# A change to a kernel

A Trainium2 kernel in raw Bass. Each change is traced through the code before it is run; then its result is given, and at the end why.

## The inputs

From the reference program:

~~~python
D_MODEL = 1024
BATCH = 1
SEQ = 512
DEPTH = 1
GRID_W = 64
CTX_LEN = 256
NORM_EPS = 1e-6
N_MOD = 6
MLA_HEADS = 8
MLA_NOPE = 64
MLA_ROPE = 32
MLA_V = 64
MLA_Q_LORA = 256
MLA_KV_LORA = 128
ROPE_BASE = 10000.0
Q_BLOCK = 128
S5_WIDTH = 512
S5_GROUP = 16
S5_GROUPS = S5_WIDTH // S5_GROUP
S5_STATE = 64
S5_DT_MIN = 0.001
S5_DT_MAX = 0.1
HY_WIDTH = 512
HY_ORDER = 2
HY_BANDS = 16
HY_POS_DIM = 1 + 2 * HY_BANDS
HY_FILTER_HIDDEN = 64
HY_FILTER_OUT = HY_ORDER * 2 * HY_WIDTH
HY_DECAY_TARGET = 1e-2
HY_DECAY_SHORT = 0.3
HY_DECAY_LONG = 1.5
HY_DECAY_SHIFT = 0.05
N_BRANCH = 3
D_FF = -(-8 * D_MODEL // (3 * 256)) * 256
OFF_CQ = 0
OFF_CKV = OFF_CQ + MLA_Q_LORA
OFF_KR = OFF_CKV + MLA_KV_LORA
OFF_S5 = OFF_KR + MLA_ROPE
OFF_HY = OFF_S5 + S5_WIDTH
OFF_GATE = OFF_HY + 3 * HY_WIDTH
IN_WIDTH = OFF_GATE + N_BRANCH * D_MODEL
kernel_name = "hybrid_mla_s5_hyena_prefix_dit"
~~~

The reference program's inputs, by name, type and shape:

~~~text
x: float32 [1, 512, 1024]
c: float32 [1, 1024]
ctx: float32 [1, 256, 1024]
c_ctx: float32 [1024]
ada_w: float32 [1, 1024, 6144]
ada_b: float32 [1, 6144]
norm_mix: float32 [1, 1024]
w_in: float32 [1, 1024, 5536]
mla_q_norm: float32 [1, 256]
mla_w_uq: float32 [1, 256, 768]
mla_kv_norm: float32 [1, 128]
mla_w_ukv: float32 [1, 128, 1024]
s5_lam_re: float32 [1, 2, 32, 64]
s5_lam_im: float32 [1, 2, 32, 64]
s5_log_dt: float32 [1, 2, 32]
s5_b_re: float32 [1, 2, 32, 64, 16]
s5_b_im: float32 [1, 2, 32, 64, 16]
s5_c_re: float32 [1, 2, 32, 16, 64]
s5_c_im: float32 [1, 2, 32, 16, 64]
s5_d: float32 [1, 512]
s5_w_glu: float32 [1, 512, 512]
hy_conv_w: float32 [1, 3, 1536]
hy_conv_b: float32 [1, 1536]
hy_f_w1: float32 [1, 33, 64]
hy_f_b1: float32 [1, 64]
hy_f_w2: float32 [1, 64, 64]
hy_f_b2: float32 [1, 64]
hy_f_w3: float32 [1, 64, 2048]
hy_f_freq: float32 [1, 64]
hy_bias: float32 [1, 2, 512]
w_branch_mla: float32 [1, 512, 1024]
w_branch_s5: float32 [1, 512, 1024]
w_branch_hy: float32 [1, 512, 1024]
w_out: float32 [1, 1024, 1024]
norm_ffn: float32 [1, 1024]
ffn_w_gu: float32 [1, 1024, 5632]
ffn_w_down: float32 [1, 2816, 1024]
final_norm: float32 [1024]
~~~

## The kernel

This version passes the check below. Parts that the changes do not touch are left out, as marked.

~~~python
from contextlib import ExitStack
import concourse.bass as bass
from concourse import mybir
F32 = mybir.dt.float32
F32R = mybir.dt.float32r
ACT = mybir.ActivationFunctionType
ALU = mybir.AluOpType
AX = mybir.AxisListType
P = 128
D = 1024
KD = D // P
T = 512
TT = T // P
TC = 256
TTC = TC // P
EPS = 1e-6
HEADS, NOPE, ROPE, VD = 8, 64, 32, 64
QK = NOPE + ROPE
QL, KVL = 256, 128
KEYS = T + TC
KT = KEYS // P
# ... lines 22 to 25 left out
NCX, NCC = T // L, TC // L
NCH = NCX + NCC
# ... lines 28 to 39 left out
C_ID, C_EYE16, C_GS, C_ALT, C_E9, C_K = 0, 128, 144, 148, 276, 285
C_N = C_K + NCH
# ... lines 42 to 51 left out
NHYP = 4
def build(nc, a, scratch, out):
    base = (nc.sbuf_base + 31) // 32 * 32
    ctx = ExitStack()
    with ctx:
        def sem(name):
            return ctx.enter_context(nc.semaphore(name))
        class Region:
            def __init__(self, start, end):
                self.at, self.end = start, end
            def __call__(self, name, shape, dt=F32):
                n = 4
                for s in shape[1:]:
                    n *= s
                n = (n + 31) // 32 * 32
                t = nc.alloc_sbuf_tensor_at(name, shape, dt, offset=base + self.at)
                self.at += n
                assert self.at <= self.end, (name, self.at, self.end)
                return t
        PS = ctx.enter_context(nc.psum_tensor("PS", [P, 8 * 512], F32))
        def bank(b, n=512, o=0):
            return PS[:, 512 * b + o:512 * b + o + n]
        K = 1024
        r = Region(0, 14 * K)
        cst = r("cst", [P, C_N])
        ident = cst[:, C_ID:C_ID + P]
        vc1 = r("vc1", [P, VROWS])
        vc2 = r("vc2", [P, 36])
        vc3 = r("vc3", [64, 3])
# ... lines 81 to 86 left out
        altr = r("altr", [P, P], F32R)
        alt_row = r("alt_row", [1, T], F32R)
        tmp = [r(f"tmp{i}", [P, T]) for i in range(3)]
# ... lines 90 to 102 left out
        Z = 94 * K
# ... lines 104 to 107 left out
        o_hi = r("o_hi", [P, TT, T], F32R)
        o_lo = r("o_lo", [P, TT, T], F32R)
# ... lines 110 to 116 left out
        xt = r("xt", [P, TT + TTC, D])
# ... lines 118 to 125 left out
        qtok = r("qtok", [P, TT, HEADS, QK])
        kvT_hi = r("kvT_hi", [P, KEYS], F32R)
        kvT_lo = r("kvT_lo", [P, KEYS], F32R)
        krtok = r("krtok", [P, KT, ROPE])
        b_at = r.at
        r = Region(c_at, Z + 97 * K)
        rope = r("rope", [P, TT, 2, 16])
# ... lines 133 to 139 stand in the diff
        kT_hi = r("kT_hi", [QK, KEYS], F32R)
        kT_lo = r("kT_lo", [QK, KEYS], F32R)
        qT_hi = r("qT_hi", [QK, T], F32R)
        qT_lo = r("qT_lo", [QK, T], F32R)
        v_hi = r("v_hi", [P, KT, 2, VD], F32R)
# ... lines 145 to 155 left out
        merged = r("merged", [P, KD, T])
# ... lines 157 to 205 left out
        e_hi = r("e_hi", [P, TT, T], F32R)
        e_lo = r("e_lo", [P, TT, T], F32R)
# ... lines 208 to 214 left out
        hid2 = r("hid2", [64, T])
# ... lines 216 to 226 left out
        hid1 = r("hid1", [64, T])
        harg = r("harg", [64, T])
        hrnd = r("hrnd", [64, T])
        zpos = r("zpos", [33, T])
        w12 = r("w12", [64, 2, 64])
        r = Region(Z + 16 * K, Z + 104 * K)
        act_hi = r("act_hi", [P, FT, T], F32R)
        act_lo = r("act_lo", [P, FT, T], F32R)
# ... lines 235 to 240 stand in the diff
        sqk = [r(f"sqk{i}", [P, T]) for i in range(2)]
# ... lines 242 to 244 left out
        bank_free = [sem(f"bank_free{b}") for b in range(8)]
# ... lines 246 to 248 left out
        s_phase = sem("phase")
        s_act, s_dve, s_dvx = sem("act_chain"), sem("dve_chain"), sem("dve_for_others")
        ld = {n: sem("in_" + n) for n in ("small", "x", "ctx", "rope", "uch", "kfilt", "kread", "s5", "ytok",
                                          "hyp", "w3", "win", "hyb", "x2", "fnorm", "out")}
        mm = {n: sem("pe_" + n) for n in ("vec", "ada", "xT", "s5in", "uT", "proj", "nT", "q", "att", "merge",
                                          "s5", "glu", "hy", "out", "norm", "up", "down", "end")}
        s = {n: sem("s_" + n) for n in (
            "silu", "vc", "s5a", "sq", "var", "sqrt", "xh", "htmp", "hth", "htl", "mod", "us", "zn", "ntmp", "nth", "ntl",
# ... lines 257 to 263 stand in the diff
            chunks.append((src, kt, n, kind, dest))
# ... lines 265 to 314 left out
        ends = {}
        taken = {}
        counts = {}
        def close(ins, which, name):
            counts[which] = counts.get(which, 0) + 1
            ins.then_inc(mm[which], 1)
            ends[name] = (mm[which], counts[which])
        def wait(eng, at):
            eng.wait_ge(at[0], at[1])
        block = ctx.enter_context(nc.Block())
        @block.tensor
        def _(pe):
            nxt = [0]
            def open_(b, name):
                if uses[b]:
                    pe.wait_ge(bank_free[b], uses[b])
                uses[b] += 1
                taken[name] = (bank_free[b], uses[b])
# ... lines 333 to 354 left out
            def phase_end(k):
                pe.drain().then_inc(s_phase, 1)
                pe.wait_ge(s_phase, 3 * k)
# ... lines 358 to 385 left out
                    ada_turned(g - 1, 1, g == 1)
# ... lines 387 to 408 stand in the diff
                    for k in range(2):
                        ins = mm3(bank(t), tokens(t, 2 * i + k), (w[0][:, k, :], w[1][:, k, :]),
# ... lines 411 to 418 stand in the diff
                for t in range(KT):
# ... lines 420 to 500 left out
            for h in range(HEADS):
# ... lines 502 to 528 left out
                if h % 2 == 0:
# ... lines 530 to 536 stand in the diff
                    for part in range(2):
                        for hf in range(2):
                            b = 4 + 2 * part + hf
                            open_(b, ("ct", part, hf))
                            for i in range(4):
                                ins = pe.transpose(bank(b, P, i * P)[0:ST], cld[:, part, 4 * hf + i, :], ident)
                            close(ins, "s5", ("ct", part, hf))
                elif step == 2:
                    pe.wait_ge(s["s5row"], 1)
                    open_(0, "s5row")
# ... lines 547 to 553 stand in the diff
                    open_(b, ("gate", j, m))
                    for k in range(KD):
                        ins = mm3(bank(b), (w[0][:, k, :], w[1][:, k, :]), (h_hi[:, k, :], h_lo[:, k, :]),
                                  k == 0, k == KD - 1)
                    close(ins, "merge", ("gate", j, m))
# ... lines 559 to 564 stand in the diff
                    close(ins, "merge", ("branch", j, m))
# ... lines 566 to 573 stand in the diff
                pe.wait_ge(ld["kread"], 16 * L * (q + 1))
                pe.wait_ge(s["Hs"], 2 * (q + 1))
# ... lines 576 to 632 left out
            pe.wait_ge(ld["ytok"], 16 * TT * 4)
# ... lines 634 to 639 left out
            for m in range(4):
# ... lines 641 to 643 left out
                for k in range(4):
                    ins = mm3(bank(b), (w[0][:, k, :], w[1][:, k, :]), (yg_hi[:, k, :], yg_lo[:, k, :]),
# ... lines 646 to 664 stand in the diff
                      "hy", ("f", it, t))
# ... lines 666 to 707 left out
            for it, (half, o) in enumerate(CONVS):
# ... lines 709 to 745 left out
                else:
                    for i in range(2):
# ... lines 748 to 754 left out
                                False, False)
# ... lines 756 to 766 stand in the diff
                for t in range(TT):
                    ins = pe.transpose(bank(b, P, t * P), x2t[:, t, k * P:(k + 1) * P], ident)
                close(ins, "out", ("x2T", k))
            def square_sum(k):
                if k == 0:
                    open_(4, "ss")
                pe.wait_ge(s["sq2"], k + 1)
                ins = pe.matmul(bank(4), onesq[:, :], sqk[k % 2][:, :], start=(k == 0), stop=(k == KD - 1))
                close(ins, "norm", ("ssk", k))
            for m in range(KD):
                c, w = chunk()
# ... lines 778 to 783 stand in the diff
                ends[("chunk", c)] = ends[("wo", m)]
                if m:
# ... lines 786 to 799 stand in the diff
                    ends[("chunk", c)] = ends[("gu", f, u)]
# ... lines 801 to 818 left out
        def _(act):
            chain = [0]
            settled = [True]
            def after():
                if not settled[0]:
                    act.drain()
                settled[0] = False
                return act
            at = [0]
            def link(ins):
                chain[0] += 1
                ins.then_inc(s_act, 1)
                act.wait_ge(s_act, chain[0])
                settled[0] = True
# ... lines 833 to 848 left out
            def phase_end(k):
                act.drain().then_inc(s_phase, 1)
                act.wait_ge(s_phase, 3 * k)
            def copy(o, i):
                return after().activation(o, i, ACT.Copy)
# ... lines 854 to 891 left out
            for i in range(8):
# ... lines 893 to 897 left out
                copy(U[:, gs, 0:NCC], src[:, :, NCX:NCH])
                copy(U[:, gs, NCC + NCX:P], src[:, :, NCX:NCH]).then_inc(bank_free[b], 1)
            phase_end(1)
            split_to(26)
            for i in range(4):
# ... lines 903 to 908 stand in the diff
                wait(act, ends[("kr", part)])
                copy(kT_hi[NOPE:QK, k0:k0 + n], bank(part, n)[0:ROPE]).then_inc(s["aqk"], 1)
            def head_in(h):
                wait(act, ends[("qT", h)])
                copy(qT_hi[:, :], bank(0)[0:QK]).then_inc(s["aqk"], 1)
                for part, (k0, n) in enumerate(((0, T), (T, TC))):
                    wait(act, ends[("k", h, part)])
                    copy(kT_hi[0:NOPE, k0:k0 + n], bank(1 + part, n)[0:NOPE]).then_inc(s["aqk"], 1)
            def weighted(h):
                rows = slice(64 * (h % 2), 64 * (h % 2) + 64)
                act.wait_ge(s["oatt"], h + 1)
                copy(o_hi[rows, h // 2, :], tmp[2][rows, :]).then_inc(s["oth"], 1)
            head_in(0)
            for h in range(HEADS):
# ... lines 923 to 936 left out
                for kt in range(KT):
                    wait(act, ends[("pT", h, kt)])
                    o = pTa_hi[:, kt, :] if kt < 4 else pTb_hi[:, kt - 4, :]
                    copy(o, bank((4, 6, 0)[kt % 3])).then_inc(s["pTh"], 1)
# ... lines 941 to 943 left out
                copy(tmp[1][:, :], bank(1)).then_inc(bank_free[1], 1)
                if h % 2 == 0:
                    for b, t0, t1 in ((1, 0, 4), (2, 4, KT)):
                        wait(act, ends[("v", h // 2, b)])
# ... lines 948 to 954 stand in the diff
                    after().activation(dt2[:, :], dt2[:, :], ACT.Exp).then_inc(s["s5c"], 1)
                elif step == 1:
                    for part, dst in enumerate((ctr, cti)):
                        for hf in range(2):
                            b = 4 + 2 * part + hf
                            wait(act, ends[("ct", part, hf)])
# ... lines 961 to 967 left out
                    link(after().activation(row[:, 7, :], row[:, 9, :], ACT.Sin))
                    after().activation(row[:, 5, :], row[:, 5, :], ACT.Sin).then_inc(s["s5c"], 1)
                elif step == 4:
                    act.wait_ge(s["s5a"], 2)
# ... lines 972 to 977 stand in the diff
                    wait(act, ends[("gate", j, m)])
                    if m >= 2:
                        wait(act, taken[("branch", j, m - 2)])
                    after().activation(tmp[m % 2][:, :], bank(2 * (m % 4)), ACT.Sigmoid).then_inc(bank_free[2 * (m % 4)], 1)
                    if between:
                        between(m)
            merge(0, 27, s5_setup)
            phase_end(4)
            def trig(q):
                act.wait_ge(s["angle"], q + 1)
                if q >= 2:
                    act.wait_ge(s["Hs"], 2 * (q - 1))
                after().activation(tsin2[q % 2][:, :, :], ang_s[:, :, :], ACT.Sin)
                after().activation(tcos2[q % 2][:, :, :], ang_c[:, :, :], ACT.Sin).then_inc(s["trig"], 1)
            def s5_out(q, half):
                wait(act, ends[("Y", q, half)])
                if half == 0 and q:
                    act.wait_ge(ld["ytok"], 16 * TT * q)
# ... lines 996 to 1006 left out
            for q in range(4):
# ... lines 1008 to 1021 left out
                for st in range(L):
                    act.dma_start(Mt[GC * st:GC * (st + 1), :, :],
                                  scratch[q].rearrange("(g m) c -> m g c", m=GC)[:, :, (7 - st) * GC:(15 - st) * GC])\
                        .then_inc(ld["kread"], 16)
# ... lines 1026 to 1029 left out
            for k in range(4):
# ... lines 1031 to 1033 left out
                copy(yg_hi[:, k, :], yg[:, k, :]).then_inc(s["gth"], 1)
            split_to(78)
            for m in range(4):
                wait(act, ends[("glu", m)])
# ... lines 1038 to 1049 stand in the diff
                copy(ybuf[it][0][:, t, :], tmp[t % 2][:, :]).then_inc(s["hsh"], 1)
            def filter_out(it, j):
# ... lines 1052 to 1080 left out
            for it, (half, o) in enumerate(CONVS):
# ... lines 1082 to 1088 left out
                for j in range(4):
                    act.wait_ge(s["yt"], 4 * it + j + 1)
                    copy(y_hi[:, j, :], tmp[j % 2][:, :]).then_inc(s["yth"], 1)
                if it < 3:
                    filter_out(it + 1, 0)
                if o == 0:
                    for t in range(TT):
                        act.wait_ge(s["ut"], TT * half + t + 1)
                        copy(u_hi[half][:, t, :], tmp[t % 2][:, 0:HC]).then_inc(s["uth"], 1)
                else:
# ... lines 1099 to 1110 stand in the diff
                wait(act, taken[("wo", m)])
                if m >= 2:
                    wait(act, ends[("ssk", m - 2)])
                after().activation(sqk[m % 2][:, :], xT[:, m, :], ACT.Square).then_inc(s["sq2"], 1)
            act.wait_ge(s["vf"], 1)
            after().activation(srow[:, :], vrow[:, :], ACT.Sqrt).then_inc(s["sf"], 1)
# ... lines 1117 to 1128 stand in the diff
            for m in range(KD):
                split_to(179 + 4 * m + 6)
                if m:
                    wait(act, ends[("yo", m - 1)])
                    copy(ytok[:, :, (m - 1) * P:m * P], bank(4 + (m - 1) % 4).rearrange("p (t c) -> p t c", t=TT))\
                        .then_inc(bank_free[4 + (m - 1) % 4], 1)
            wait(act, ends[("yo", KD - 1)])
            copy(ytok[:, :, D - P:D], bank(7).rearrange("p (t c) -> p t c", t=TT)).then_inc(bank_free[7], 1)
# ... lines 1137 to 1139 left out
            act.drain().then_inc(s["sq"], 1)
# ... lines 1141 to 1143 left out
        def _(dve):
            chain = [0]
            settled = [True]
            def after():
                if not settled[0]:
                    dve.drain()
                settled[0] = False
                return dve
            at = [0]
            def link(ins):
                chain[0] += 1
                ins.then_inc(s_dve, 1)
                dve.wait_ge(s_dve, chain[0])
                settled[0] = True
            def tt(o, x, y, op):
                return after().tensor_tensor(o, x, y, op)
            def low(o, x, hi_):
                return after().tensor_tensor(o, x, hi_.bitcast(F32), ALU.subtract)
# ... lines 1162 to 1172 left out
            def phase_end(k):
                dve.drain().then_inc(s_phase, 1)
                dve.wait_ge(s_phase, 3 * k)
# ... lines 1176 to 1181 left out
            def reduce_angle(v, n):
                link(after().tensor_scalar(n, v, INV_2PI, ROUND, ALU.mult, ALU.add))
                link(after().tensor_scalar(n, n, ROUND, None, ALU.subtract))
                link(after().scalar_tensor_tensor(v, n, -TWO_PI_HI, v, ALU.mult, ALU.add))
                link(after().scalar_tensor_tensor(v, n, -TWO_PI_LO, v, ALU.mult, ALU.add))
                link(after().tensor_scalar(v, v, PI, -PI, ALU.min, ALU.max))
# ... lines 1188 to 1197 left out
                after().tensor_scalar(xt[:, t, :], xt[:, t, :], rs[:, 0, 5, t:t + 1], None, ALU.mult).then_inc(s["xh"], 1)
# ... lines 1199 to 1209 left out
            def low_h(j):
# ... lines 1211 to 1213 left out
                low((hc_lo if x else h_lo)[:, k, :], tmp[j % 2][:, 0:n], (hc_hi if x else h_hi)[:, k, :])\
                    .then_inc(s["htl"], 1)
# ... lines 1216 to 1222 stand in the diff
                wait(dve, taken[("xT", k, x)])
                dve.drain().then_inc(s["htmp"], 1)
# ... lines 1225 to 1228 left out
            for t in range(KT):
                dve.wait_ge(s["sq"], t + 2)
                o = 0 if t < TT else 256
                after().tensor_copy(ztok[:, t, o:416], bank(t, 416 - o, o)).then_inc(bank_free[t], 1)
# ... lines 1233 to 1245 left out
            def low_n(i):
# ... lines 1247 to 1249 left out
                low(o, tmp[i % 2][:, 0:TC if i == 3 else T], hi_).then_inc(s["ntl"], 1)
            for i in range(4):
# ... lines 1252 to 1256 left out
                wait(dve, taken[("nT", i)])
                dve.drain().then_inc(s["ntmp"], 1)
# ... lines 1259 to 1293 stand in the diff
            for part, (k0, n) in enumerate(((0, T), (T, TC))):
                dve.wait_ge(s["aqk"], part + 1)
                low(kT_lo[NOPE:QK, k0:k0 + n], bank(part, n)[0:ROPE], kT_hi[NOPE:QK, k0:k0 + n])\
                    .then_inc(bank_free[part], 1)
            def head_in(h):
                dve.wait_ge(s["aqk"], 3 + 3 * h)
                low(qT_lo[:, :], bank(0)[0:QK], qT_hi[:, :]).then_inc(bank_free[0], 1)
# ... lines 1301 to 1316 left out
            for h in range(HEADS):
# ... lines 1318 to 1330 left out
                for kt in range(KT):
                    if kt == 3 and h:
                        weighted_low(h - 1)
                    dve.wait_ge(s["pTh"], KT * h + kt + 1)
                    hi_, lo_ = (pTa_hi, pTa_lo) if kt < 4 else (pTb_hi, pTb_lo)
                    b = (4, 6, 0)[kt % 3]
                    low(lo_[:, kt % 4, :], bank(b), hi_[:, kt % 4, :]).then_inc(bank_free[b], 1)
                if h % 2 == 0:
                    for i, (b, t0, t1) in enumerate(((1, 0, 4), (2, 4, KT))):
                        dve.wait_ge(s["av"], h + i + 1)
                        low(v_lo[:, t0:t1, :, 0:VD], bank(b, (t1 - t0) * P).rearrange("p (k g v) -> p k g v", g=2, v=VD),
# ... lines 1342 to 1348 stand in the diff
                e9 = cst[:, C_E9:C_E9 + 9].unsqueeze(1).to_broadcast([P, NPD, 9])
# ... lines 1350 to 1353 left out
                if step == 0:
                    dve.wait_ge(ld["s5"], 16 * NS5)
# ... lines 1356 to 1392 left out
                elif step == 4:
# ... lines 1394 to 1404 left out
                    link(tt(bbr[:, :, :], w1_, w2_, ALU.subtract))
# ... lines 1406 to 1411 stand in the diff
                    b = 2 * (m % 4)
                    wait(dve, ends[("branch", j, m)])
                    wait(dve, taken[("gate", j, m)])
                    if j == 0:
                        tt(merged[:, m, :], bank(b + 1), tmp[m % 2][:, :], ALU.mult).then_inc(bank_free[b + 1], 1)
                    else:
                        tt(tmp[2][:, :], bank(b + 1), tmp[m % 2][:, :], ALU.mult).then_inc(bank_free[b + 1], 1)
                        wait(dve, taken[("branch", j, m)])
                        link(tt(merged[:, m, :], merged[:, m, :], tmp[2][:, :], ALU.add))
                    if between:
                        between(m)
            merge(0, 27, s5_setup)
            phase_end(4)
            def angles(q):
                kb = cst[:, C_K:C_K + NCH].unsqueeze(1).to_broadcast([P, 4, NCH])
                n = t5w[:, 0:8 * NCH]
                A, B = (x[:, :, :].rearrange("p a c -> p (a c)") for x in (ang_s, ang_c))
                if q:
# ... lines 1430 to 1437 left out
                dve.drain().then_inc(s["angle"], 1)
            angles(0)
            for q in range(4):
                tsin, tcos = tsin2[q % 2], tcos2[q % 2]
                for d in range(2):
# ... lines 1443 to 1450 left out
                    x0, x1 = (t[:, 0:512].rearrange("p (a e n) -> p a e n", a=4, e=8) for t in t5)
# ... lines 1452 to 1472 left out
                for d in range(2):
# ... lines 1474 to 1480 left out
                    x0, x1 = (t[:, 0:4 * NCH].rearrange("p (a c) -> p a c", a=4) for t in t5)
# ... lines 1482 to 1491 left out
                for d in range(2):
# ... lines 1493 to 1501 left out
                    x0, x1 = (t[:, 0:4 * NCX].rearrange("p (a c) -> p a c", a=4) for t in t5)
# ... lines 1503 to 1521 left out
            for k in range(4):
                dve.wait_ge(s["gth"], k + 1)
                low(yg_lo[:, k, :], yg[:, k, :], yg_hi[:, k, :]).then_inc(s["gtl"], 1)
            split_to(78)
            for m in range(4):
                wait(dve, taken[("glu", m)])
# ... lines 1528 to 1546 stand in the diff
                wait(dve, ends[("f", it, t)])
                dve.wait_ge(ld["win"], 16 * (n + 1))
# ... lines 1549 to 1553 left out
                if t == 0:
                    dve.wait_ge(ld["hyb"], 16 * (it + 1))
# ... lines 1556 to 1584 left out
            for it, (half, o) in enumerate(CONVS):
# ... lines 1586 to 1618 left out
                if o == 0:
# ... lines 1620 to 1622 left out
                    for t in range(TT):
# ... lines 1624 to 1627 left out
                        dve.drain().then_inc(s["ut"], 1)
# ... lines 1629 to 1631 left out
                else:
                    for i in range(2):
# ... lines 1634 to 1636 left out
                        dve.drain().then_inc(s["oun"], 1)
# ... lines 1638 to 1649 stand in the diff
                wait(dve, taken[("x2T", m)])
                after().scalar_tensor_tensor(xT[:, m, :], bank(m % 4), modx[:, 16 + m:17 + m], xT[:, m, :],
# ... lines 1652 to 1655 left out
            dve.drain().then_inc(s["vf"], 1)
            dve.wait_ge(s["sf"], 1)
            refine(vrow[:, :], srow[:, :], sqk[0][:, :], sqk[1][:, :], srow[:, :])
            def low_h2(k):
                dve.wait_ge(s["h2h"], k + 1)
                low(h_lo[:, k, :], tmp[k % 2][:, :], h_hi[:, k, :]).then_inc(s["h2l"], 1)
            for k in range(KD):
                link(tt(tmp[k % 2][:, :], xT[:, k, :], srow[:, :], ALU.mult))
                after().tensor_scalar(tmp[k % 2][:, :], tmp[k % 2][:, :], affn[:, k:k + 1], modx[:, 24 + k:25 + k],
                                  ALU.mult, ALU.add).then_inc(s["h2t"], 1)
# ... lines 1666 to 1672 stand in the diff
                wait(dve, taken[("gu", f, 0)])
                b = (2 * f + 1) % 8
                tt(tmp[f % 3][:, :], bank(b), tmp[f % 3][:, :], ALU.mult).then_inc(bank_free[b], 1)
                dve.wait_ge(s["ath"], f + 1)
                low(act_lo[:, f, :], tmp[f % 3][:, :], act_hi[:, f, :]).then_inc(s["atl"], 1)
# ... lines 1678 to 1684 left out
            dve.drain().then_inc(s["var"], 1)
            dve.wait_ge(s["sqrt"], 3)
            refine(rs[:, 2, 1, 0:TT], rs[:, 2, 2, 0:TT], rs[:, 2, 3, 0:TT], rs[:, 2, 4, 0:TT], rs[:, 2, 5, 0:TT])
            dve.wait_ge(ld["fnorm"], 16)
# ... lines 1689 to 1692 left out
        def _(pool):
            def product(o, x, y, op=ALU.mult):
                pool.drain()
                return pool.tensor_tensor(o, x, y, op)
            pool.wait_ge(s_phase, 12)
            pool.memset(bdr[:, :, :], 0.0)
            pool.memset(bdi[:, :, :], 0.0)
            for q in range(4):
                clr, cli = clr2[q % 2], cli2[q % 2]
                if q:
                    wait(pool, ends[("K", q - 1)])
                for d in range(2):
                    gl, ds = slice(16 * d + 4 * q, 16 * d + 4 * q + 4), slice(4 * d, 4 * d + 4)
                    for dst, src in ((bdr, bbr), (bdi, bbi)):
                        pool.drain()
# ... lines 1708 to 1711 left out
                for d in range(2):
# ... lines 1713 to 1719 left out
                    x0, x1 = (t[:, :, :, :] for t in t5g)
# ... lines 1721 to 1728 left out
        def _(sp):
            at = [0]
            def load(o, i, which, n=16):
                sp.dma_start(o, i).then_inc(ld[which], 16)
            def ring_to(c1):
                while at[0] <= min(c1, len(chunks) - 1):
                    c = at[0]
                    at[0] += 1
                    src, kt, n, kind, dest = chunks[c]
                    i = c % RING
                    if c >= RING:
                        p = c - RING
                        if chunks[p][3] == "plain":
                            wait(sp, ends[("chunk", p)])
                        else:
                            sp.wait_ge(s_lo, nth_split[p] + 1)
                    sp.dma_start(raw[i][:, 0:kt * n].rearrange("p (k n) -> p k n", k=kt), src).then_inc(raw_in[i], 16)
# ... lines 1746 to 1756 left out
            for t in range(KT):
                wait(sp, taken[("us", t)])
                load(uch[16 * t:16 * t + 16, :, :], us[:, t, :], "uch")
            wait(sp, ends[("us", KT - 1)])
# ... lines 1761 to 1767 stand in the diff
            for part, name in enumerate(("s5_b_re", "s5_b_im")):
# ... lines 1769 to 1780 stand in the diff
                    wait(sp, ends[("f", it - 1, TT - 1)])
                    sp.wait_ge(s["hs"], TT * (it - 1) + 1)
                load(w3[:, :, :], a["hy_f_w3"].rearrange("h (o d c) -> h o d c", o=2, d=2)[:, o, :, hs], "w3")
                load(hyb[:, :], a["hy_bias"][o:o + 1, hs], "hyb")
                for t in range(TT):
                    n = TT * it + t
                    if n:
                        sp.wait_ge(s["hs"], n)
                    load(win[:, :, :], a["window"][t * P:(t + 1) * P].rearrange("p (o d c) -> p o d c", o=2, d=2)
                         [:, o, :, hs], "win")
                    if n == 0:
# ... lines 1792 to 1799 stand in the diff
            load(fnorm[:, :], a["final_norm"].rearrange("(r n) -> r n", r=1).to_broadcast([P, D]), "fnorm")
            for t in range(TT):
                sp.wait_ge(s["fin"], t + 1)
                load(out[t * P:(t + 1) * P, :], ytok[:, t, :], "out")
            sp.wait_ge(ld["out"], 16 * TT)
def _constants():
# ... lines 1806 to 1820 left out
    zpos = np.concatenate([t, np.cos(bands * w), -np.sin(bands * w)], axis=-1).T
# ... lines 1822 to 1825 left out
    rope = np.stack([np.cos(ang2), np.sin(ang2)], axis=1)
    alt = np.where(n % 2, -1.0, 1.0)[None, :]
# ... lines 1828 to 1860 left out
~~~

## The check

Each version is built for the chip and then run in the instruction-level simulator with its race detector on. The run must end, and the outputs must be finite and agree with the reference within bounds. A version can fail by a data race, a semaphore race, a deadlock, NaN or inf, wrong values, a read of memory that it has not written, or a refusal by the build. The simulator fills memory that was never written with NaN and refuses most reads of bytes that still belong to an earlier tile.

## Change 1, to the kernel above

~~~diff
--- before.py
+++ after.py
@@ -133,7 +133,6 @@
         ztok = r("ztok", [P, KT, 416])
         qnT_hi = r("qnT_hi", [P, 2, T], F32R)
         qnT_lo = r("qnT_lo", [P, 2, T], F32R)
-        rt = r("rt", [P, 4, HEADS, 16])
         sq1 = r("sq1", [P, 256])
         r = Region(b_at, Z + 81 * K)
         prob = r("prob", [P, TT, KEYS])
@@ -235,6 +234,7 @@
         r = Region(Z + 16 * K, Z + 104 * K)
         m_hi = r("m_hi", [P, KD, T], F32R)
         m_lo = r("m_lo", [P, KD, T], F32R)
+        r = Region(Z + 64 * K, Z + 104 * K)
         x2t = r("x2t", [P, TT, D])
         xT = merged
         r = Region(Z + 104 * K, ZEND)
@@ -257,7 +257,7 @@
             "qrope", "krope", "av", "rc", "diag", "oatt", "aqk", "exp", "max", "pTh", "oun", "oth", "otl", "sig", "s5row", "s5col",
             "s5c", "angle", "trig", "mag", "bb", "pm", "cl", "K2", "WTd", "rot", "Hs", "Yq", "gelu", "gtmp", "gth", "gtl",
             "hya", "hys", "hid", "zc", "zt", "cv", "hs", "hsh", "hsl", "yt", "yth", "ytl", "ut", "uth", "utl",
-            "alt", "gsc", "nyq", "mh", "ml", "x1", "sq2", "vf", "sf", "h2t", "h2h", "h2l", "silf", "at", "ath",
+            "alt", "mg", "gsc", "nyq", "mh", "ml", "x1", "sq2", "vf", "sf", "h2t", "h2h", "h2l", "silf", "at", "ath",
             "atl", "x3", "yo", "fin")}
         chunks = []
         def add(src, kt, n, kind="split", dest=None):
@@ -387,22 +387,21 @@
             ada_turned(3, 1, False)
             taken["ada0"] = taken[("adaT", 0)]
             ends["ada0"] = ends[("adaT", 3)]
-            pe.wait_ge(s["xh"], TT + TTC)
-            for k in range(KD):
-                open_(2 + k % 3, ("xT", k, 0))
-                for t in range(TT):
-                    ins = pe.transpose(bank(2 + k % 3, P, t * P), xt[:, t, k * P:(k + 1) * P], ident)
-                close(ins, "xT", ("xT", k, 0))
-                open_(5 + k % 3, ("xT", k, 1))
-                for t in range(TTC):
-                    ins = pe.transpose(bank(5 + k % 3, P, t * P), xt[:, TT + t, k * P:(k + 1) * P], ident)
-                close(ins, "xT", ("xT", k, 1))
+            def turned(k):
+                for b, t0, t1 in ((6, 0, TT), (7, TT, KT)):
+                    open_(b, ("xT", k, b - 6))
+                    for t in range(t0, t1):
+                        ins = pe.transpose(bank(b, P, (t - t0) * P), xt[:, t, k * P:(k + 1) * P], ident)
+                    close(ins, "xT", ("xT", k, b - 6))
             def tokens(t, k):
                 hi_, lo_, o = (h_hi, h_lo, t) if t < TT else (hc_hi, hc_lo, t - TT)
                 return hi_[:, k, o * P:(o + 1) * P], lo_[:, k, o * P:(o + 1) * P]
-            pe.wait_ge(s["htl"], 2 * KD)
+            pe.wait_ge(s["xh"], TT + TTC)
+            for k in range(3):
+                turned(k)
             for i in range(4):
                 c, w = chunk()
+                pe.wait_ge(s["htl"], 4 * (i + 1))
                 for t in range(KT):
                     if i == 0:
                         open_(t, ("us", t))
@@ -411,8 +410,12 @@
                                   i == 0 and k == 0, i == 3 and k == 1)
                     if i == 3:
                         close(ins, "s5in", ("us", t))
+                    if t == 2 and 2 * i + 3 < KD:
+                        turned(2 * i + 3)
                 if i < 3:
                     close(ins, "s5in", ("chunk", c))
+                if 2 * i + 4 < KD:
+                    turned(2 * i + 4)
             ends[("chunk", c)] = ends[("us", KT - 1)]
             for i in range(4):
                 c, w = chunk()
@@ -530,7 +533,15 @@
                     values(h // 2)
             weighted(HEADS - 1)
             ends[("chunk", c)] = ends[("v", HEADS // 2 - 1, 2)]
-            phase_end(3)
+            def hyena_setup(step):
+                if step in (1, 4):
+                    if step == 1:
+                        pe.wait_ge(ld["hyp"], 16 * NHYP)
+                    else:
+                        pe.wait_ge(s["hid"], 1)
+                    open_(0, ("hid", step // 4))
+                    w, x = (w12[0:33, 0, :], zpos) if step == 1 else (w12[:, 1, :], hid1)
+                    close(pe.matmul(bank(0)[0:64], w, x[:, :], start=True, stop=True), "hy", ("hid", step // 4))
             def s5_setup(step):
                 if step == 0:
                     pe.wait_ge(ld["s5"], 16 * NS5)
@@ -547,7 +558,7 @@
                     for i in range(4):
                         ins = pe.transpose(bank(0, NPD, i * NPD), row[:, 8 + i, :], cst[0:NPD, C_ID:C_ID + NPD])
                     close(ins, "s5", "s5row")
-            def merge(j, x, between=None):
+            def merge(j, x, ready, between=None):
                 for m in range(KD):
                     b = 2 * (m % 4)
                     c, w = chunk()
@@ -559,6 +570,8 @@
                     ends[("chunk", c)] = ends[("gate", j, m)]
                     c, w = chunk()
                     open_(b + 1, ("branch", j, m))
+                    if m == 0:
+                        pe.wait_ge(s["otl"], ready)
                     for k in range(4):
                         ins = mm3(bank(b + 1), (w[0][:, k, :], w[1][:, k, :]), (x[0][:, k, :], x[1][:, k, :]),
                                   k == 0, k == 3)
@@ -566,8 +579,7 @@
                     ends[("chunk", c)] = ends[("branch", j, m)]
                     if between:
                         between(m)
-            pe.wait_ge(s["otl"], HEADS)
-            merge(0, (o_hi, o_lo), s5_setup)
+            merge(0, (o_hi, o_lo), HEADS, s5_setup)
             phase_end(4)
             def s5_out(q, half):
                 clr, cli = clr2[q % 2], cli2[q % 2]
@@ -646,19 +658,11 @@
                               k == 0, k == 3)
                 close(ins, "glu", ("glu", m))
                 ends[("chunk", c)] = ends[("glu", m)]
-            pe.wait_ge(s["otl"], HEADS + 4)
-            merge(1, (o_hi, o_lo))
-            phase_end(5)
-            pe.wait_ge(ld["hyp"], 16 * NHYP)
-            open_(0, ("hid", 0))
-            close(pe.matmul(bank(0)[0:64], w12[0:33, 0, :], zpos[:, :], start=True, stop=True), "hy", ("hid", 0))
-            pe.wait_ge(s["hid"], 1)
-            open_(0, ("hid", 1))
-            close(pe.matmul(bank(0)[0:64], w12[:, 1, :], hid1[:, :], start=True, stop=True), "hy", ("hid", 1))
-            pe.wait_ge(s["hid"], 2)
+            merge(1, (o_hi, o_lo), HEADS + 4, hyena_setup)
             pe.wait_ge(s["alt"], 2)
             def taps(it, t):
                 if t == 0:
+                    pe.wait_ge(s["hid"], 2)
                     pe.wait_ge(ld["w3"], 16 * (it + 1))
                 open_(5, ("f", it, t))
                 close(pe.matmul(bank(5), hid2[:, t * P:(t + 1) * P], w3[:, :, :], start=True, stop=True),
@@ -756,11 +760,8 @@
                         pe.matmul(bank(b), nyh[:, cs], alt_row[:, :], start=False, stop=False)
                         close(pe.matmul(bank(b), nyl[:, cs], alt_row[:, :], start=False, stop=True),
                               "hy", ("c", it, i))
-            pe.wait_ge(s["otl"], HEADS + 8)
-            merge(2, (e_hi, e_lo))
-            phase_end(6)
+            merge(2, (e_hi, e_lo), HEADS + 8)
             pe.wait_ge(ld["x2"], 16)
-            pe.wait_ge(s["ml"], KD)
             for k in range(KD):
                 b = 4 + k % 4
                 open_(b, ("x2T", k))
@@ -778,6 +779,8 @@
                 b = m % 4
                 open_(b, ("wo", m))
                 for k in range(KD):
+                    if m == 0:
+                        pe.wait_ge(s["ml"], k + 1)
                     ins = mm3(bank(b), (w[0][:, k, :], w[1][:, k, :]), (m_hi[:, k, :], m_lo[:, k, :]),
                               k == 0, k == KD - 1)
                 close(ins, "out", ("wo", m))
@@ -786,14 +789,14 @@
                     square_sum(m - 1)
             square_sum(KD - 1)
             ends["ss"] = ends[("ssk", KD - 1)]
-            phase_end(7)
-            pe.wait_ge(s["h2l"], KD)
             for f in range(FT):
                 for u in range(2):
                     c, w = chunk()
                     b = (2 * f + u) % 8
                     open_(b, ("gu", f, u))
                     for k in range(KD):
+                        if f == 0 and u == 0:
+                            pe.wait_ge(s["h2l"], k + 1)
                         ins = mm3(bank(b), (w[0][:, k, :], w[1][:, k, :]), (h_hi[:, k, :], h_lo[:, k, :]),
                                   k == 0, k == KD - 1)
                     close(ins, "up", ("gu", f, u))
@@ -903,6 +906,12 @@
                 act.wait_ge(s["ntmp"], i + 1)
                 o = (qnT_hi[:, 0, :], qnT_hi[:, 1, :], kvT_hi[:, 0:T], kvT_hi[:, T:KEYS])[i]
                 copy(o, tmp[i % 2][:, 0:TC if i == 3 else T]).then_inc(s["nth"], 1)
+            for t in range(TT):
+                for hf in range(2):
+                    b = 4 + (2 * t + hf) % 4
+                    wait(act, ends[("q", t, hf)])
+                    copy(qtok[:, t, 4 * hf:4 * hf + 4, :].rearrange("p h d -> p (h d)"), bank(b, 384))\
+                        .then_inc(bank_free[b], 1)
             phase_end(2)
             split_to(29)
             for part, (k0, n) in enumerate(((0, T), (T, TC))):
@@ -948,7 +957,6 @@
                         copy(v_hi[:, t0:t1, :, 0:VD], bank(b, (t1 - t0) * P).rearrange("p (k g v) -> p k g v", g=2, v=VD))\
                             .then_inc(s["av"], 1)
             weighted(HEADS - 1)
-            phase_end(3)
             def s5_setup(step):
                 if step == 0:
                     act.wait_ge(ld["s5"], 16 * NS5)
@@ -972,6 +980,14 @@
                     link(after().activation(lt[:, 2, :], lt[:, 2, :], ACT.Exp))
                     link(after().activation(lt[:, 0, :], lt[:, 0, :], ACT.Sin))
                     after().activation(lt[:, 1, :], lt[:, 1, :], ACT.Sin).then_inc(s["s5c"], 1)
+            def hyena_setup(step):
+                if step in (3, 6):
+                    i = step // 3 - 1
+                    act.wait_ge(s["hya"], i + 1)
+                    after().activation((hid1, hid2)[i][:, :], harg[:, :], ACT.Sin).then_inc(s["hid"], 1)
+            def merged_hi(m):
+                act.wait_ge(s["mg"], m + 1)
+                copy(m_hi[:, m, :], merged[:, m, :]).then_inc(s["mh"], 1)
             def merge(j, c0, between=None):
                 for m in range(KD):
                     split_to(c0 + 2 * m + 3)
@@ -1038,12 +1054,9 @@
                 after().activation(tmp[m % 2][:, :], bank(7 * (m % 2)), ACT.Sigmoid).then_inc(bank_free[7 * (m % 2)], 1)
                 act.wait_ge(s["oun"], m + 1)
                 copy(o_hi[:, m, :], yg[:, m, :]).then_inc(s["oth"], 1)
-            merge(1, 79)
+            merge(1, 79, hyena_setup)
             split_to(94)
-            phase_end(5)
-            for i in range(2):
-                act.wait_ge(s["hya"], i + 1)
-                after().activation((hid1, hid2)[i][:, :], harg[:, :], ACT.Sin).then_inc(s["hid"], 1)
+            wait(act, taken[("branch", 1, KD - 1)])
             def taps_hi(it, t):
                 n = TT * it + t
                 act.wait_ge(s["hs"], n + 1)
@@ -1099,12 +1112,11 @@
                     for i in range(2):
                         act.wait_ge(s["oun"], 4 + 2 * half + i + 1)
                         copy(e_hi[:, 2 * half + i, :], tmp[i][:, :]).then_inc(s["oth"], 1)
-            merge(2, 111)
-            phase_end(6)
-            for k in range(KD):
-                copy(m_hi[:, k, :], merged[:, k, :]).then_inc(s["mh"], 1)
+            merge(2, 111, lambda m: m and merged_hi(m - 1))
+            merged_hi(KD - 1)
             for k in range(KD):
                 wait(act, ends[("x2T", k)])
+                act.wait_ge(s["ml"], k + 1)
                 copy(xT[:, k, :], bank(4 + k % 4)).then_inc(bank_free[4 + k % 4], 1)
             for m in range(KD):
                 split_to(127 + m + 2)
@@ -1117,12 +1129,13 @@
             for k in range(KD):
                 act.wait_ge(s["h2t"], k + 1)
                 copy(h_hi[:, k, :], tmp[k % 2][:, :]).then_inc(s["h2h"], 1)
-            phase_end(7)
             for f in range(FT):
                 split_to(135 + 2 * f + 3)
                 wait(act, ends[("gu", f, 0)])
                 if f >= 3:
                     act.wait_ge(s["atl"], f - 2)
+                elif f == 0:
+                    act.wait_ge(s["h2l"], KD)
                 after().activation(tmp[f % 3][:, :], bank((2 * f) % 8), ACT.Silu).then_inc(bank_free[(2 * f) % 8], 1)
                 wait(act, taken[("gu", f, 1)])
                 copy(act_hi[:, f, :], tmp[f % 3][:, :]).then_inc(s["ath"], 1)
@@ -1216,7 +1229,7 @@
             for j in range(2 * KD):
                 k, x = j // 2, j % 2
                 n = TC if x else T
-                b = (5 if x else 2) + k % 3
+                b = 6 + x
                 wait(dve, ends[("xT", k, x)])
                 after().tensor_scalar(tmp[j % 2][:, 0:n], bank(b, n), amix[:, x, k:k + 1],
                                   (modc if x else modx)[:, k:k + 1], ALU.mult, ALU.add).then_inc(bank_free[b], 1)
@@ -1259,35 +1272,25 @@
                 if i:
                     low_n(i - 1)
             low_n(3)
-            def rotate(x1, x2, cos, sin, o1, o2, shape):
-                r_ = [rt[:, i, 0:shape[1], :] for i in range(4)]
+            def rotate(x1, x2, cos, sin, n, shape):
+                r_ = [x[:, 0:n].rearrange(shape[0], **shape[1]) for x in tmp]
                 tt(r_[0], x1, cos, ALU.mult)
                 tt(r_[1], x2, sin, ALU.mult)
-                tt(r_[2], x1, sin, ALU.mult)
-                link(tt(r_[3], x2, cos, ALU.mult))
-                tt(o1, r_[0], r_[1], ALU.subtract)
-                return tt(o2, r_[2], r_[3], ALU.add)
+                link(tt(r_[2], x1, sin, ALU.mult))
+                link(tt(x1, r_[0], r_[1], ALU.subtract))
+                link(tt(r_[0], x2, cos, ALU.mult))
+                link(tt(x2, r_[2], r_[0], ALU.add))
             dve.wait_ge(ld["rope"], 16)
-            for t in range(KT):
-                kr = ztok[:, t, 384:416]
-                if t < TT:
-                    c_, s_ = rope[:, t, 0:1, :], rope[:, t, 1:2, :]
-                    k1, k2 = kr[:, 0::2].unsqueeze(1), kr[:, 1::2].unsqueeze(1)
-                    o = krtok[:, t, :]
-                    link(rotate(k1, k2, c_, s_, o[:, 0::2].unsqueeze(1), o[:, 1::2].unsqueeze(1), (P, 1)))
-                else:
-                    after().tensor_copy(krtok[:, t, :], kr)
+            link(after().tensor_copy(krtok[:, :, :], ztok[:, :, 384:416]))
+            rotate(krtok[:, 0:TT, 0::2], krtok[:, 0:TT, 1::2], rope[:, :, 0, :], rope[:, :, 1, :], TT * 16,
+                   ("p (t f) -> p t f", {"t": TT}))
             for t in range(TT):
                 for hf in range(2):
-                    b = 4 + (2 * t + hf) % 4
-                    wait(dve, ends[("q", t, hf)])
-                    after().tensor_copy(qtok[:, t, 4 * hf:4 * hf + 4, :].rearrange("p h d -> p (h d)"), bank(b, 384))\
-                        .then_inc(bank_free[b], 1)
                     wait(dve, taken[("q", t, hf)])
-                q = qtok[:, t, :, NOPE:QK]
-                c_ = rope[:, t, 0:1, :].to_broadcast([P, HEADS, 16])
-                s_ = rope[:, t, 1:2, :].to_broadcast([P, HEADS, 16])
-                link(rotate(q[:, :, 0::2], q[:, :, 1::2], c_, s_, q[:, :, 0::2], q[:, :, 1::2], (P, HEADS)))
+            shape4 = [P, TT, HEADS, 16]
+            rotate(qtok[:, :, :, NOPE:QK:2], qtok[:, :, :, NOPE + 1:QK:2],
+                   rope[:, :, 0, :].unsqueeze(2).to_broadcast(shape4), rope[:, :, 1, :].unsqueeze(2).to_broadcast(shape4),
+                   T, ("p (t h f) -> p t h f", {"t": TT, "h": HEADS}))
             phase_end(2)
             split_to(29)
             link(after().memset(ones[:, :], 1.0))
@@ -1342,7 +1345,6 @@
                             v_hi[:, t0:t1, :, 0:VD]).then_inc(bank_free[b], 1)
             weighted(HEADS - 1)
             weighted_low(HEADS - 1)
-            phase_end(3)
             def s5_setup(step):
                 def R(i):
                     return row[:, i, :]
@@ -1406,6 +1408,20 @@
                     link(tt(w1_, cr_, bld[:, 1], ALU.mult))
                     link(tt(w2_, ci_, bld[:, 0], ALU.mult))
                     link(tt(bbi[:, :, :], w1_, w2_, ALU.add))
+            def hyena_setup(step):
+                if step == 1:
+                    dve.wait_ge(ld["hyp"], 16 * NHYP)
+                    after().tensor_copy(altr[:, :], cst[:, C_ALT:C_ALT + P]).then_inc(s["alt"], 1)
+                    after().tensor_copy(alt_row[:, :], hrnd[0:1, :]).then_inc(s["alt"], 1)
+                    dve.wait_ge(s["alt"], 2)
+                elif step in (2, 5):
+                    i = step // 3
+                    wait(dve, ends[("hid", i)])
+                    after().tensor_scalar(harg[:, :], bank(0)[0:64], vc3[:, i:i + 1], vc3[:, 2:3], ALU.add, ALU.mult)\
+                        .then_inc(bank_free[0], 1)
+                    wait(dve, taken[("hid", i)])
+                    reduce_angle(harg[:, :], hrnd[:, :])
+                    dve.drain().then_inc(s["hya"], 1)
             def merge(j, c0, between=None):
                 for m in range(KD):
                     split_to(c0 + 2 * m + 3)
@@ -1528,19 +1544,7 @@
                 tt(yg[:, m, :], yg[:, m, :], tmp[m % 2][:, :], ALU.mult).then_inc(s["oun"], 1)
                 dve.wait_ge(s["oth"], HEADS + m + 1)
                 low(o_lo[:, m, :], yg[:, m, :], o_hi[:, m, :]).then_inc(s["otl"], 1)
-            merge(1, 79)
-            phase_end(5)
-            dve.wait_ge(ld["hyp"], 16 * NHYP)
-            after().tensor_copy(altr[:, :], cst[:, C_ALT:C_ALT + P]).then_inc(s["alt"], 1)
-            after().tensor_copy(alt_row[:, :], hrnd[0:1, :]).then_inc(s["alt"], 1)
-            dve.wait_ge(s["alt"], 2)
-            for i in range(2):
-                wait(dve, ends[("hid", i)])
-                after().tensor_scalar(harg[:, :], bank(0)[0:64], vc3[:, i:i + 1], vc3[:, 2:3], ALU.add, ALU.mult)\
-                    .then_inc(bank_free[0], 1)
-                wait(dve, taken[("hid", i)])
-                reduce_angle(harg[:, :], hrnd[:, :])
-                dve.drain().then_inc(s["hya"], 1)
+            merge(1, 79, hyena_setup)
             def taps_out(it, t):
                 n = TT * it + t
                 p = tmp[t % 2]
@@ -1638,12 +1642,16 @@
                         dve.wait_ge(s["oth"], HEADS + 4 + 2 * half + i + 1)
                         low(e_lo[:, 2 * half + i, :], tmp[i][:, :], e_hi[:, 2 * half + i, :])\
                             .then_inc(s["otl"], 1)
-            merge(2, 111)
-            phase_end(6)
+            def merged_low(m):
+                dve.wait_ge(s["mh"], m + 1)
+                low(m_lo[:, m, :], merged[:, m, :], m_hi[:, m, :]).then_inc(s["ml"], 1)
+            def merged_out(m):
+                dve.drain().then_inc(s["mg"], 1)
+                if m:
+                    merged_low(m - 1)
+            merge(2, 111, merged_out)
+            merged_low(KD - 1)
             link(after().memset(onesq[:, :], 1.0))
-            for k in range(KD):
-                dve.wait_ge(s["mh"], k + 1)
-                low(m_lo[:, k, :], merged[:, k, :], m_hi[:, k, :]).then_inc(s["ml"], 1)
             for m in range(KD):
                 split_to(127 + m + 2)
                 wait(dve, ends[("wo", m)])
@@ -1666,7 +1674,6 @@
                 if k:
                     low_h2(k - 1)
             low_h2(KD - 1)
-            phase_end(7)
             for f in range(FT):
                 split_to(135 + 2 * f + 3)
                 wait(dve, ends[("gu", f, 1)])
@@ -1761,7 +1768,7 @@
             sp.wait_ge(s["htl"], 2 * KD)
             load(rope[:, :, :, :], a["rope"].rearrange("(t p) x f -> p t x f", p=P), "rope")
             ring_to(29)
-            sp.wait_ge(s_phase, 9)
+            sp.wait_ge(s["otl"], HEADS)
             load(row[:, 0, :], a["s5_lam_re"], "s5")
             load(row[:, 1, :], a["s5_lam_im"], "s5")
             load(dt2[:, :], a["s5_log_dt"], "s5")
@@ -1769,12 +1776,13 @@
                 load(bld[:, part], a[name], "s5")
             for part, name in enumerate(("s5_c_re", "s5_c_im")):
                 load(cld[:, part], a[name], "s5")
-            ring_to(98)
-            sp.wait_ge(s_phase, 15)
+            ring_to(82)
+            sp.wait_ge(s["otl"], HEADS + 4)
             load(w12[0:33, 0, :], a["hy_f_w1"], "hyp")
             load(w12[:, 1, :], a["hy_f_w2"], "hyp")
             load(zpos[:, :], a["zpos"], "hyp")
             load(hrnd[0:1, :], a["alt_row"], "hyp")
+            ring_to(98)
             for it, (half, o) in enumerate(CONVS):
                 hs = slice(half * HC, (half + 1) * HC)
                 if it:
@@ -1792,8 +1800,7 @@
                         ring_to(110)
                 if it == 0:
                     ring_to(114)
-            ring_to(128)
-            sp.wait_ge(s_phase, 18)
+            wait(sp, taken[("c", 3, 1)])
             load(x2t[:, :, :], a["x"].rearrange("(t p) d -> p t d", p=P), "x2")
             ring_to(len(chunks) - 1)
             wait(sp, ends[("gu", FT - 1, 1)])
~~~

### Trace

1. The diff, hunk by hunk.
 - Layout: `rt` goes. `m_hi`/`m_lo` keep Z+16K, and `x2t` gets its own region at Z+64K.
 - Semaphores: `mg` is added.
 - PE xT: transposes move from banks 2–7 to banks 6/7, interleaved with the s5 input projection. The single `htl` wait becomes `4 * (i + 1)`.
 - PE: `phase_end(3)`, `(5)`, `(6)` and `(7)` are removed. `hyena_setup` is added, `merge` takes `ready`, and `ml` and `h2l` are waited per k.
 - ACT: the q copy out of banks 4–7 arrives. Phase ends 3, 5, 6 and 7 are removed; `hyena_setup` and `merged_hi` are added, with waits on `ml` and `h2l`.
 - DVE: xT evacuation uses `b = 6 + x`. `rotate` is batched over `tmp`. Phase ends 3, 5, 6 and 7 are removed; `hyena_setup`, `merged_low` and `merged_out` are added.
 - SP: `s_phase` waits of 9, 15 and 18 become `otl` 8, `otl` 12 and `taken[("c", 3, 1)]`. The ring points move to 82 and 98.

2. Do the interleaved transposes starve the projection? KT = 6, so `us` holds banks 0–5 and `turned` uses 6 and 7. PE issues turned(0..2) first. At i=0 it waits `htl` >= 4, which needs k = 0, 1. DVE emits low_h(j-1) in trip j, so `htl` 4 needs trip j=4, which is k=2 and already issued. During i=0 come turned(3) after t=2 and turned(4) at the end. At i=1, `htl` 8 needs j=8, or k=4: issued. During i=1 come 5 and 6. At i=2, `htl` 12 needs k=6: issued, and turned(7) follows. At i=3, `htl` 16 needs all eight, and all are issued. No cycle arises.

3. Are banks 6/7 protected? `open_` waits `bank_free[b] >= uses[b]`, and DVE's `tensor_scalar(... bank(b, n) ...)` with `b = 6 + x` carries `.then_inc(bank_free[b], 1)`. The x=0 part uses `b - 6 = 0`, four tiles; x=1 uses two. Names and banks agree on both sides.

4. The q copy moves to ACT. ACT waits `ends[("q", t, hf)]` and increments `bank_free[b]`. DVE then waits `taken[("q", t, hf)]` for all eight before rotating `qtok`. The copy needs the q matmuls, which need DVE's low_n(3), placed before DVE's wait. That order is satisfiable.

5. The batched `rotate`: krtok views are [P,4,16], with `tmp[:, 0:64]` split t=4. The q views `NOPE:QK:2` and `NOPE + 1:QK:2` give 16 elements each (64..94, 65..95), shape [P,4,8,16] = 512 = T. r_0 = x1·cos, r_1 = x2·sin, r_2 = x1·sin are linked before x1 is overwritten. Then r_0 = x2·cos, linked, and x2 = r_2 + r_0. The values are right. ACT's reads of `tmp[0]`/`tmp[1]` for qn end at `nth` 4, which low_n(3) follows in the printed pattern. All operands are in SBUF on the Vector engine.

6. Which waits leave with `phase_end(3)`? SP's s5 loads now wait `otl` >= HEADS. That eighth increment is DVE's `weighted_low(7)`, behind `oth`, which is behind `oatt` 8. PE opens `branch` m=0 and then waits `otl` >= 8 before reading `o_hi`/`o_lo`. ACT's first sigmoid into `tmp[0]` comes after ACT's own `weighted(7)`, which waited `oatt` 8. The buffers at `row`, `bld` and `cld` are declared in lines left out, so exact aliases cannot be checked; the printed waits do order them after attention.

7. What about the barrier's arithmetic? Each engine defines
 `pe.drain().then_inc(s_phase, 1)` and `pe.wait_ge(s_phase, 3 * k)`,
 with the same form on ACT and DVE. The threshold comes from the argument k, not from a count of calls. The definitions are printed outside the diff and are unchanged.
 - After `phase_end(1)`: three increments, value 3, wait 3.
 - After `phase_end(2)`: value 6, wait 6.
 - `phase_end(3)`: removed in all three engines, so the value stays 6.
 - `phase_end(4)`: printed as context after `merge(0, ...)` for PE, and after `merge(0, 27, s5_setup)` for ACT and DVE. Three drains bring the value to 9, while each engine waits for 12.

8. Does anyone else supply the missing three? Pool only waits: `pool.wait_ge(s_phase, 12)`, before its first memset. SP had waits at 9, 15 and 18, never increments. The old values fit exactly three increments per phase: SP waited 9 after phase 3, 15 after phase 5 and 18 after phase 6. A surplus of hidden increments would have made those waits pass early. Removed calls 5, 6 and 7 come later in program order on engines that are already stopped, and they exist no more. The value therefore tops out at 9.

9. Could a barrier end be skipped, so that the wait is not reached? PE reaches `phase_end(4)` after merge 0; its last gate and branch banks are freed by ACT and DVE inside their own merge loops. The s5 loads wait on `otl` 8, which is reached. All three arrive and stop at 9 < 12. Pool stays at its first wait, and SP then waits for `otl` 12, whose last four increments lie behind phase 4 on DVE.

10. The remaining places, briefly. `hyena_setup` would run matmuls at m=1 and m=4, DVE at 1, 2 and 5, ACT at 3 and 6. `hid` 1 comes from ACT step 3, before PE step 4, so that chain closes. `merged_out` drains before `mg`, and `merged_hi(m-1)` on ACT follows. `x2t` at 64K does not overlap the 32 KiB of `m_hi`/`m_lo` from 16K to 48K. These lie behind phase 4 and are never reached.

11. Weighing. The changed code before phase 4 closes on its printed waits: the banks through `open_`/`bank_free`, the projection through `htl`, and the s5 loads through `otl`. The possible risk there is an unseen alias after the removed third barrier. The certain fault is the barrier count: `phase_end(4)` asks for 12 where only 9 increments can exist, on every schedule. The forecast is a hang of PE, ACT, DVE, Pool and SP at the end of the first merge.

Verdict before the run: it deadlocks (chance of passing: 3 in 100).

### Result

The version deadlocked.

~~~text
DeadlockException: Deadlock detected!
simulate(): machine quiescent with 7 timeline(s) still parked — deadlock:
  Core 0: PL is stuck at I-12714 (Memset, kernel.py:1705): phase (Sem114) is 9 and must be >= 12. Everything found on this core that adds to it has run; DVE I-10517 (Drain, just before kernel.py:1172) is the last in program order.
  Core 0: ACT is stuck at I-8002 (EventSemaphore, just before kernel.py:1006): phase (Sem114) is 9 and must be >= 12. Everything found on this core that adds to it has run; DVE I-10517 (Drain, just before kernel.py:1172) is the last in program order.
  Core 0: DVE is stuck at I-10519 (Drain, just before kernel.py:1172): phase (Sem114) is 9 and must be >= 12. Everything found on this core that adds to it has run; DVE I-10517 (Drain, just before kernel.py:1172) is the last in program order.
  Core 0: PE is stuck at I-2092 (EventSemaphore, just before kernel.py:611): phase (Sem114) is 9 and must be >= 12. Everything found on this core that adds to it has run; DVE I-10517 (Drain, just before kernel.py:1172) is the last in program order.
  Core 0: SP is stuck at I-13002 (DMACopy, kernel.py:1752): pe_ada (Sem135) is 20 and must be >= 21. PE I-2173 (Matmult, kernel.py:369) would add 1, but comes 72 instructions after I-2092, where PE is stuck; 39 more instructions would add to it.
~~~

## Trying a fix

Steps 7 and 8 found this: phase (Sem114) is 9, while PE, ACT, DVE and PL need 12. SP's wait for pe_ada 21 follows from PE's stop. The barrier became the third, so its argument must be 3 on three engines, and Pool's own threshold 9.

~~~diff
--- before.py
+++ after.py
@@ -581,5 +581,5 @@
                         between(m)
             merge(0, (o_hi, o_lo), HEADS, s5_setup)
-            phase_end(4)
+            phase_end(3)
             def s5_out(q, half):
                 clr, cli = clr2[q % 2], cli2[q % 2]
@@ -999,5 +999,5 @@
                         between(m)
             merge(0, 27, s5_setup)
-            phase_end(4)
+            phase_end(3)
             def trig(q):
                 act.wait_ge(s["angle"], q + 1)
@@ -1438,5 +1438,5 @@
                         between(m)
             merge(0, 27, s5_setup)
-            phase_end(4)
+            phase_end(3)
             def angles(q):
                 kb = cst[:, C_K:C_K + NCH].unsqueeze(1).to_broadcast([P, 4, NCH])
@@ -1702,5 +1702,5 @@
                 pool.drain()
                 return pool.tensor_tensor(o, x, y, op)
-            pool.wait_ge(s_phase, 12)
+            pool.wait_ge(s_phase, 9)
             pool.memset(bdr[:, :, :], 0.0)
             pool.memset(bdi[:, :, :], 0.0)
~~~

Three barriers give nine increments, and the remaining one after merge 0 now asks for nine, as does Pool; none can pass before all three engines drain there. No space or count else changes. The risk lies behind it: `hyena_setup` inside merge 1, the earlier window and `x2t` loads, and `m_hi` written during merge 2 have never run, and their aliases rest on left-out lines. The printed waits there close, so a pass is likelier than not. Chance of passing: 68 in 100.

The patched version passed the check.

The run confirms that four thresholds cure the hang: all three engines still drain after merge 0 before any goes on. No order is added and nothing of the change is given up. The later code that the forecast worried about passed as well, though no hunk there was tested alone, and the patched version was not run on a chip. No printed line shows another place to mend.

## Why change 1 failed

The rule comes from the code: `phase_end(k)` adds one per engine by `drain().then_inc(s_phase, 1)` and then waits for `3 * k`, so k must equal the number of calls that each engine has made by then, this one included. Before the change the call `phase_end(3)` supplied the increments that the later waits count. A chip would hang too (not run): the Trainium skill's page on debugging hangs lists an unsatisfiable set of semaphore waits as a usual cause.

The trace in hindsight. Steps 7 and 8 decided it, and both hold.

Step 9 is false in "SP then waits for `otl` 12". SP never gets there: it is parked on `pe_ada`, likely inside `ring_to(82)`, which comes before the `otl` wait.

Step 6 left aliases after the removed third barrier open because declarations are not printed. The patched version, which has no barrier there either, passes the check, so that doubt is settled for the simulator only.

To carry over. When a change adds or deletes one of several numbered barriers whose threshold is computed from an explicit index, recount the increments for every later barrier and for every other engine's literal wait on that semaphore.
